# A change to a kernel

A Trainium2 kernel in Tile. Each change is traced through the code before it is run; then its result is given, and at the end why.

## The inputs

From the reference program:

~~~python
D_MODEL = 2048
BATCH = 1
SEQ = 256
DEPTH = 1
D_MIX = D_MODEL
D_MLSTM = D_MIX // 2
D_HGRN = D_MIX - D_MLSTM
M_HEADS = 4
M_DV = D_MLSTM // M_HEADS
M_DQK = M_DV // 2
H_HEADS = 8
H_DH = D_HGRN // H_HEADS
CONV_W = 4
CHUNK = 64
D_FF = int(math.ceil(8 * D_MODEL / 3 / 256)) * 256
N_MOD = 6
EPS = 1e-5
DEEPNORM_ALPHA = (2 * DEPTH) ** 0.25
DEEPNORM_BETA = (8 * DEPTH) ** -0.25
IN_COLS = (2 * M_HEADS * M_DQK,
           D_MLSTM,
           D_MLSTM,
           M_HEADS,
           M_HEADS,
           D_HGRN,
           D_HGRN,
           D_HGRN,
           D_HGRN)
D_IN = sum(IN_COLS)
SPLIT_IDX = tuple(int(s) for s in np.cumsum(IN_COLS)[:-1])
kernel_name = "hymba_mlstm_hgrn2_deepnorm_adaln"
_first_inputs = setup_inputs
_narrow_inputs = setup_inputs
~~~

The reference program's inputs, by name, type and shape:

~~~text
x: float32 [1, 256, 2048]
c: float32 [1, 2048]
w_mod: float32 [1, 2048, 12288]
b_mod: float32 [1, 12288]
w_in: float32 [1, 2048, 7176]
conv_w: float32 [1, 4, 1024]
conv_b: float32 [1, 1024]
b_igate: float32 [1, 4]
b_fgate: float32 [1, 4]
mlstm_norm_w: float32 [1, 1024]
hgrn_norm_w: float32 [1, 1024]
lb_logits: float32 [1, 1024]
w_out: float32 [1, 2048, 2048]
ln1_g: float32 [1, 2048]
ln1_b: float32 [1, 2048]
w_gate: float32 [1, 2048, 5632]
w_up: float32 [1, 2048, 5632]
w_down: float32 [1, 5632, 2048]
ln2_g: float32 [1, 2048]
ln2_b: float32 [1, 2048]
~~~

## The kernel

This version passes the check below. Parts that the changes do not touch are left out, as marked.

~~~python
import concourse.bass as bass
from concourse import mybir
F32 = mybir.dt.float32
F32R = mybir.dt.float32r
U8 = mybir.dt.uint8
AF = mybir.ActivationFunctionType
ALU = mybir.AluOpType
P = 128
T = 256
D = 2048
KT = D // P
DFF = 5632
FB = DFF // P
ALPHA = 2.0 ** 0.25
# ... lines 15 to 31 stand in the diff
        for c in range(2):
            plan.append((k, 1, SECT["fq"] + 1024 * c, 1024))
    def four(k0, s, c0):
        if s in "iv":
# ... lines 36 to 41 left out
    for s in ("v", "o"):
        for i in range(2):
            for g in range(NG):
                four(g * KG, s, SECT[s] + 512 * i)
    return plan
def build(nc, tc, d):
# ... lines 48 to 58 stand in the diff
        def A(dt=F32, n=2048, name="a"):
            cnt[0] += 1
            return big.tile([P, n], dt, tag="a", name=f"{name}{cnt[0]}")
        def M(n=1024, name="m"):
            cnt[0] += 1
            return med.tile([P, n], F32, tag="m", name=f"{name}{cnt[0]}")
        def ps():
            cnt[0] += 1
            return psp.tile([P, 512], F32, tag="ps", name=f"ps{cnt[0]}")
        def S(n, tag, p=P, bufs=None, dt=F32):
# ... lines 69 to 121 stand in the diff
            tt(lo, src, hi.bitcast(F32), ALU.subtract)
        def pair(n):
            return [A(F32R, name=f"{n}h{i}") for i in range(2)], [A(F32R, name=f"{n}l{i}") for i in range(2)]
        def kt(tiles, k):
            t = tiles[k // 8]
            return t[:, (k % 8) * T : (k % 8) * T + T]
# ... lines 128 to 137 left out
        def gA(banks, h, l, nk, n, uh, ul, k0, first, last):
            for t in range(2):
                o = banks[t][:, :n]
                for k in range(nk):
                    w = slice(k * n, k * n + n)
                    a = kt(uh, k0 + k)[:, t * P : t * P + P]
                    b = kt(ul, k0 + k)[:, t * P : t * P + P]
                    mm(o, a, h[:, w], start=first and k == 0, stop=False, skip_group_check=True)
# ... lines 146 to 154 stand in the diff
            if s == "fq":
                o = acc["q" if i < 4 else "f"][:, (i % 4) * 512 : (i % 4) * 512 + 512]
            elif s == "i":
                o = acc["i"][:, i[1] * 1024 + i[0] * 512 : i[1] * 1024 + i[0] * 512 + 512]
# ... lines 159 to 162 left out
            else:
                tt(o, b, o, ALU.add)
        wi = [0]
        def next_win():
            i = wi[0]
# ... lines 168 to 185 stand in the diff
            evac(0, "fq", i, fqb[i])
        def four(s, banks, k0, first, last):
            for c, (h, l) in enumerate(next_win()):
                if s in "iv":
                    gA(banks, h, l, 2, 512, uh, ul, k0 + 2 * c, first and c == 0, last and c == 1)
                else:
                    gB(banks[c : c + 1], h, l, 4, 256, uh, ul, k0, first, last)
                yield c
        def group_tile(g, s, i):
            banks = [ps(), ps()]
# ... lines 196 to 201 stand in the diff
        def full_k(s, i, out):
            banks = [ps(), ps()]
            for g in range(NG):
                for _ in four(s, banks, g * KG, g == 0, g == NG - 1):
                    yield
            for j, b in enumerate(banks):
# ... lines 208 to 224 stand in the diff
        lb, lnm = lbt[:, 16:24], lbt[:, 24:32]
        yy = {}
        def lower_bound():
            e, pr = lbt[:, 0:8], lbt[:, 8:16]
            tt(e, pc("lb", 0, 8), pc("lb", 0, 8), ALU.subtract)
            act(e, e, AF.Exp)
            nc.vector.reciprocal(pr, e)
            tt(pr, pr, e, ALU.mult)
            tt(lb, pr, pr, ALU.subtract)
            act(lnm, lb, AF.Ln, scale=-1.0, bias=1.0)
        def hgrn(hf):
            W = 1024
            hs = slice(hf * W, hf * W + W)
            q, f, gg, iv = acc["q"][:, hs], acc["f"][:, hs], acc["g"][:, hs], acc["i"]
# ... lines 239 to 242 left out
            ls = M(name="ls")
# ... lines 244 to 247 left out
            for h in range(4):
                sl = slice(h * T, h * T + T)
                act(t2[:, sl], t2[:, sl], AF.Ln, scale=lb[:, 4 * hf + h : 4 * hf + h + 1], bias=1.0)
            yield
            lf = M(name="lf")
            tt(lf, ls, t2, ALU.add)
# ... lines 254 to 269 stand in the diff
            cm = S(T, "cm", bufs=1)
            def blocks(l, r):
                o = ps()
                for i in range(8):
# ... lines 274 to 286 left out
            for li, c in enumerate(LEVELS):
# ... lines 288 to 292 left out
                tt(v(w, 0), v(kb, 0), ref, ALU.add)
                tt(v(w, 1), v(b, 1), ref, ALU.subtract)
                act(w, w, AF.Exp)
                tt(v(w, 1), v(w, 1), v(q, 1), ALU.mult)
# ... lines 297 to 319 stand in the diff
            c4 = lambda t: t.rearrange("p (h c t) -> p h c t", h=4, c=4)
            for c in range(3):
                tt(c4(ke)[:, :, c, :], c4(kb)[:, :, c, :], c4(b)[:, :, c, 63:64].broadcast_to([P, 4, 64]), ALU.add)
            act(c4(ke)[:, :, 0:3, :], c4(ke)[:, :, 0:3, :], AF.Exp)
            act(c4(qe)[:, :, 1:4, :], c4(b)[:, :, 1:4, :], AF.Exp)
            e3 = S(8, "eb").rearrange("p (h c) -> p h c", h=4)
            nc.vector.tensor_copy(e3, c4(qe)[:, :, 1:3, 63])
            tt(c4(qe)[:, :, 1:4, :], c4(qe)[:, :, 1:4, :], c4(q)[:, :, 1:4, :], ALU.mult)
            yield
            o = ps()
# ... lines 330 to 345 stand in the diff
                o = ps()
# ... lines 347 to 359 stand in the diff
                for j in range(2):
                    h = 2 * hp + j
                    stt(rs[:, j * T : j * T + T], rs[:, j * T : j * T + T], pc("hn", 4 * hf + h), gg[:, h * T : h * T + T], ALU.mult, ALU.mult)
# ... lines 363 to 397 stand in the diff
            stt(row(1), row(1), 0.0, row(2), ALU.min, ALU.subtract)
            nc.gpsimd.memset(row(3), 1.0)
            nc.vector.tensor_tensor_scan(row(4), row(3), row(1), 0.0, ALU.mult, ALU.add)
            tt(row(0), row(0), row(4), ALU.subtract)
            nc.vector.tensor_tensor_scan(row(5), row(3), row(0), 0.0, ALU.mult, ALU.max)
            tt(row(4), row(4), row(5), ALU.add)
            ts(row(6), row(5), -1.0, None, ALU.mult)
            act(row(7), row(4), AF.Exp, scale=-1.0)
            o = ps()
            for t in range(2):
# ... lines 408 to 552 stand in the diff
                act(rs, rs, AF.Exp, scale=-0.5)
                return mu, rs
        n1 = Norm(z, xa, lambda k: col(2, k), None)
# ... lines 556 to 590 stand in the diff
        n2 = None
        wd = 0
        for half in range(2):
# ... lines 594 to 600 stand in the diff
            j0 = 0
            if half == 0:
# ... lines 603 to 608 stand in the diff
                            wsl = slice(j * P, j * P + P)
# ... lines 610 to 617 stand in the diff
                bank = ps()
                for w in range(2):
                    o = bank[:, w * T : w * T + T]
                    for c, (h, l) in enumerate(wtile(d["wg2"][(half * HB + j - 8) * 2 + w])):
                        for k in range(8):
                            wsl = slice(k * P, k * P + P)
                            kk = 8 * c + k
                            mm(o, h[:, wsl], kt(u2h, kk), start=kk == 0 and w == 0, stop=False, skip_group_check=True)
# ... lines 626 to 655 stand in the diff
def lay(x, c, w_mod, b_mod, w_in, conv_w, conv_b, b_igate, b_fgate, mlstm_norm_w, hgrn_norm_w, lb_logits, w_out, ln1_g, ln1_b, w_gate, w_up, w_down, ln2_g, ln2_b):
    import numpy as np
    def tile(w, k0, nk, c0, n):
# ... lines 659 to 678 stand in the diff
    a["wd"] = np.stack([np.concatenate([tile(wd, 22 * half + k0, nk, j * P, 256)] + [np.zeros((P, 512), np.float32)] * (nk == 6), axis=1) for half in range(2) for j in range(0, KT, 2) for k0, nk in ((0, 8), (8, 8), (16, 6))])
    kc = np.zeros((P, NCST), np.float32)
    s = np.arange(P)
# ... lines 682 to 686 left out
    a["kc"] = kc
    mk = np.zeros((P, 160), np.float32)
    for i, cc in enumerate((1, 2, 4, 8, 16)):
# ... lines 690 to 695 stand in the diff
    import concourse.bacc as bacc
    import concourse.tile as tile
    from concourse.bass_utils import run_bass_kernel_spmd as run
# ... lines 699 to 707 left out
~~~

## The check

Each version is built for the chip and then run in the instruction-level simulator with its race detector on. The run must end, and the outputs must be finite and agree with the reference within bounds. A version can fail by a data race, a semaphore race, a deadlock, NaN or inf, wrong values, a read of memory that it has not written, or a refusal by the build. The simulator fills memory that was never written with NaN and refuses most reads of bytes that still belong to an earlier tile. Tile gives a tile its slot at its first write; tiles of one tag take their slots in the order in which the code first writes them, while other ready work may be reordered; a deadlock over slots is found when the kernel is built.

## Change 1, to the kernel above

~~~diff
--- before.py
+++ after.py
@@ -15,17 +15,21 @@
 EPS = 1e-5
 LEVELS = (2, 4, 8, 16, 32)
 SECT = {"fq": 3080, "qk": 0, "i": 5128, "g": 6152, "v": 1024, "o": 2048}
-GROUP_TILES = [("fq", 0), ("fq", 1), ("fq", 2), ("fq", 3), ("qk", 0), ("qk", 1), ("i", 0), ("i", 1), ("g", 0), ("g", 1)]
+GROUP_TILES = [("fq", 0), ("fq", 1), ("fq", 2), ("fq", 3), ("qk", 0), ("qk", 1), ("g", 0), ("g", 1), ("i", 0), ("i", 1)]
 NG = 4
 KG = KT // NG
 PK = {}
 _at = 0
-for _n, _w in (("bmod", 96), ("cw", 32), ("cb", 8), ("mn", 8), ("hn", 8), ("lb", 8), ("l1g", 16), ("l1b", 16), ("l2g", 16), ("l2b", 16), ("big", 1), ("bfg", 1)):
+for _n, _w in (("bmod", 96), ("cw", 32), ("cb", 8), ("mn", 8), ("hn", 8), ("lb", 8), ("l1g", 16), ("l1b", 16), ("l2g", 16), ("l2b", 16), ("big", 1), ("bfg", 1), ("c", 16)):
     PK[_n] = (_at, _at + _w)
     _at += _w
 NPK = _at
 CST = {"ident": (0, 128), "diag": (128, 160), "causal": (160, 544), "none": (544, 544)}
 NCST = 544
+PE_SECT = (2,)
+DVE_SECT = ()
+RATE = (1.2, 1.2, 1.2)
+CFG = dict(big=12, med=9, wr=5, mr=3, wh=3, wl=3, s5=3, t=4)
 def win_plan():
     plan = []
     for k in range(KG):
@@ -48,11 +52,12 @@
     from contextlib import ExitStack
     with ExitStack() as ctx:
         cst = ctx.enter_context(tc.tile_pool(name="cst", bufs=1))
-        wr = ctx.enter_context(tc.tile_pool(name="wr", bufs=3))
-        wh = ctx.enter_context(tc.tile_pool(name="wh", bufs=3))
-        wl = ctx.enter_context(tc.tile_pool(name="wl", bufs=3))
-        big = ctx.enter_context(tc.tile_pool(name="big", bufs=12))
-        med = ctx.enter_context(tc.tile_pool(name="med", bufs=9))
+        wr = ctx.enter_context(tc.tile_pool(name="wr", bufs=CFG["wr"]))
+        wh = ctx.enter_context(tc.tile_pool(name="wh", bufs=CFG["wh"]))
+        wl = ctx.enter_context(tc.tile_pool(name="wl", bufs=CFG["wl"]))
+        mr = ctx.enter_context(tc.tile_pool(name="mr", bufs=CFG["mr"]))
+        big = ctx.enter_context(tc.tile_pool(name="big", bufs=CFG["big"]))
+        med = ctx.enter_context(tc.tile_pool(name="med", bufs=CFG["med"]))
         sm = ctx.enter_context(tc.tile_pool(name="sm", bufs=2))
         psp = ctx.enter_context(tc.tile_pool(name="psp", bufs=8, space=bass.MemoryType.PSUM))
         cnt = [0]
@@ -69,53 +74,103 @@
             cnt[0] += 1
             kw = {} if bufs is None else {"bufs": bufs}
             return sm.tile([p, n], dt, tag=tag, name=f"{tag}{cnt[0]}", **kw)
+        sets = {AF.Exp: "natural_log_exp_and_others", AF.Ln: "natural_log_exp_and_others", AF.Silu: "silu_and_others", AF.Sigmoid: "sigmoid_and_others"}
+        table = {"set": None, "load": None, "used": []}
+        order = mybir.DependencyInfo(mybir.DependencyClass.NoSync, mybir.DependencyReason.DATA)
+        def use_set(f):
+            if table["set"] == sets[f]:
+                return
+            load = nc.scalar.preload_act_table_set(sets[f]).ins
+            for i in table["used"]:
+                tc.add_manual_dep(load, i.name, order, reason="table")
+            table.update(set=sets[f], load=load, used=[])
         def act(out, in_, f, **kw):
-            nc.scalar.activation(out, in_, f, **kw)
+            if f in sets:
+                use_set(f)
+            i = nc.scalar.activation(out, in_, f, **kw).ins
+            if f in sets:
+                tc.add_manual_dep(i, table["load"].name, order, reason="table")
+                table["used"].append(i)
         tt = nc.vector.tensor_tensor
         ts = nc.vector.tensor_scalar
         stt = nc.vector.scalar_tensor_tensor
         mm = nc.tensor.matmul
         cb = A(name="cb")
-        nc.sync.dma_start(cb, d["c"].broadcast_to([P, D]))
+        crow = M(name="crow")
+        nc.sync.dma_start(crow[0:1], d["c"][:, 0:1024])
+        nc.sync.dma_start(crow[64:65], d["c"][:, 1024:2048])
         pk = cst.tile([P, NPK], F32, name="pk")
         nc.sync.dma_start(pk, d["pk"])
         kc = cst.tile([P, NCST], F32, name="kc")
         mk = cst.tile([P, 160], U8, name="mk")
-        xT = [A(name="xT") for _ in range(2)]
         def pc(n, i=0, w=1):
             return pk[:, PK[n][0] + i : PK[n][0] + i + w]
         ident = kc[:, 0:128]
         eps = cst.tile([P, 1], F32, name="eps")
         nc.gpsimd.memset(eps, EPS)
         ones = {}
-        for n in (128, 256, 1024, 2048):
+        for n in (128, 256, 768, 2048):
             ones[n] = cst.tile([P, P], F32, name=f"ones{n}")
             nc.gpsimd.memset(ones[n], 1.0 / n)
         one = cst.tile([P, P], F32, name="one1")
         nc.gpsimd.memset(one, 1.0)
-        act(cb, cb, AF.Silu)
+        for i in range(4):
+            o = ps()
+            p0 = 64 * (i // 2)
+            mm(o, one[p0 : p0 + 1, :], crow[p0 : p0 + 1, 512 * (i % 2) : 512 * (i % 2) + 512], start=True, stop=True)
+            act(cb[:, 512 * i : 512 * i + 512], o, AF.Silu)
         init = cst.tile([P, 96], F32, name="init")
         nc.vector.tensor_copy(init, pc("bmod", 0, 96))
         for s in (1, 2, 4, 5):
-            ts(init[:, 16 * s : 16 * s + 16], pc("bmod", 16 * s, 16), 1.0, None, ALU.add) if s != 3 else None
+            ts(init[:, 16 * s : 16 * s + 16], pc("bmod", 16 * s, 16), 1.0, None, ALU.add)
+        ca = cst.tile([P, 16], F32, name="ca")
+        act(ca, pc("c", 0, 16), AF.Silu)
         modc = cst.tile([P, 96], F32, name="modc")
         def mod(j):
-            t = wr.tile([P, 2048], F32, tag="w", name=f"m{j}")
-            nc.sync.dma_start(t, d["wmod"][j])
-            nc.vector.tensor_tensor_reduce(t, t, cb, 1.0, init[:, j : j + 1], ALU.mult, ALU.add, modc[:, j : j + 1])
+            a = S(1, "ma", bufs=4)
+            for w in range(2):
+                t = mr.tile([P, 1024], F32, tag="m", name=f"m{j}_{w}")
+                nc.sync.dma_start(t, d["wmod"][2 * j + w])
+                i0, o = (init[:, j : j + 1], a) if w == 0 else (a, modc[:, j : j + 1])
+                nc.vector.tensor_tensor_reduce(t, t, cb[:, 1024 * w : 1024 * w + 1024], 1.0, i0, ALU.mult, ALU.add, o)
+                yield
+        def run(gen):
+            for _ in gen:
+                pass
+        def mod_pe(i, s):
+            acc = psp.tile([P, 512], F32, tag="ps", name=f"mp{s}")
+            for k in range(KT):
+                for w in range(2):
+                    t = mr.tile([P, 1024], F32, tag="m", name=f"mk{s}_{k}_{w}")
+                    nc.sync.dma_start(t, d["wmk"][2 * (KT * i + k) + w])
+                    for j in range(4):
+                        q = slice(32 * j, 32 * j + 32)
+                        mm(acc[q, T * w : T * w + T], ca[:, k : k + 1].broadcast_to([P, 32]), t[:, T * j : T * j + T], start=k == 0 and w == 0, stop=k == KT - 1, tile_position=(0, 32 * j), skip_group_check=True)
+                    if k < KT - 1 or w == 0:
+                        yield
+            row = S(512, "s5", bufs=CFG["s5"])
+            act(row, acc, AF.Copy)
+            o = ps()
+            for j in range(4):
+                nc.tensor.transpose(o[:, P * j : P * j + P], row[:, P * j : P * j + P], ident)
+            for w in range(2):
+                for e in range(2):
+                    c = slice(16 * s + 8 * w + e, 16 * s + 8 * w + 8, 2)
+                    a = P * (2 * w + e)
+                    tt(modc[:, c], o[:, a : a + P : 32], init[:, c], ALU.add)
+            yield
         def col(s, k):
             return modc[:, 16 * s + k : 16 * s + k + 1]
         def wtile(src, n=2048, cut=1024):
-            cnt[0] += 1
-            r = wr.tile([P, 2048], F32, tag="w", name=f"wr{cnt[0]}")
-            nc.sync.dma_start(r[:, :n], src)
             for a in range(0, n, cut):
                 m = min(cut, n - a)
                 cnt[0] += 1
+                r = wr.tile([P, 1024], F32, tag="w", name=f"wr{cnt[0]}")
+                nc.sync.dma_start(r[:, :m], src[a // cut][:, :m])
                 h = wh.tile([P, 1024], F32R, tag="h", name=f"wh{cnt[0]}")
-                act(h[:, :m], r[:, a : a + m], AF.Copy)
+                act(h[:, :m], r[:, :m], AF.Copy)
                 l = wl.tile([P, 1024], F32R, tag="l", name=f"wl{cnt[0]}")
-                tt(l[:, :m], r[:, a : a + m], h[:, :m].bitcast(F32), ALU.subtract)
+                tt(l[:, :m], r[:, :m], h[:, :m].bitcast(F32), ALU.subtract)
                 yield h, l
         def split(hi, lo, src):
             act(hi, src, AF.Copy)
@@ -146,9 +201,13 @@
                     mm(o, a, l[:, w], start=False, stop=False, skip_group_check=True)
                     mm(o, b, h[:, w], start=False, stop=last and k == nk - 1, skip_group_check=True)
         uh, ul = pair("u")
+        xt = {}
         def make_u(k):
-            u = S(T, "t", bufs=3)
-            ts(u, kt(xT, k), col(1, k), col(0, k), ALU.mult, ALU.add)
+            u = S(T, "t", bufs=CFG["t"])
+            if k % 4 == 0:
+                xt["t"] = M(name="xT")
+                nc.sync.dma_start(xt["t"], d["x"][k // 4])
+            act(u, xt["t"][:, (k % 4) * T : (k % 4) * T + T], AF.Identity, scale=col(1, k), bias=col(0, k))
             split(kt(uh, k), kt(ul, k), u)
         acc = {"q": A(name="q"), "f": A(name="f"), "i": A(name="i"), "g": A(name="g"), "qk": A(name="qk")}
         def evac(g, s, i, b):
@@ -168,18 +227,15 @@
             wi[0] += 1
             return wtile(d["win"][i])
         for k in range(KG):
-            mod(16 + k)
-            mod(k)
+            run(mod(16 + k))
+            run(mod(k))
+            make_u(k)
             if k == 0:
-                for i in range(2):
-                    nc.sync.dma_start(xT[i], d["x"][i])
+                fqb = [ps() for _ in range(8)]
                 nc.sync.dma_start(kc, d["kc"])
                 mf = M(160, name="mf")
                 nc.sync.dma_start(mf, d["mk"])
                 nc.vector.tensor_copy(mk, mf)
-            make_u(k)
-            if k == 0:
-                fqb = [ps() for _ in range(8)]
             for c, (h, l) in enumerate(next_win()):
                 gB(fqb[4 * c : 4 * c + 4], h, l, 1, 1024, uh, ul, k, k == 0, k == KG - 1)
         for i in range(8):
@@ -196,6 +252,7 @@
             for c in four(s, banks, g * KG, True, True):
                 if s != "i":
                     evac(g, s, 2 * i + c, banks[c])
+                yield
             if s == "i":
                 for j in range(2):
                     evac(g, s, (i, j), banks[j])
@@ -208,17 +265,31 @@
                 if s == "v":
                     act(out[:, j * 1024 + i * 512 : j * 1024 + i * 512 + 512], b, AF.Copy)
                 else:
-                    act(out[:, i * 1024 + j * 512 : i * 1024 + j * 512 + 512], b, AF.Sigmoid)
-        for g in range(NG):
-            mods = [] if g == NG - 1 else [m for k in range((g + 1) * KG, (g + 2) * KG) for m in (("m", 16 + k), ("m", k), ("u", k))]
+                    act(out[:, i * 1024 + j * 512 : i * 1024 + j * 512 + 512], b, AF.Copy)
+        def kgroup(g):
+            todo = []
+            if g < NG - 1:
+                for k in range((g + 1) * KG, (g + 2) * KG):
+                    todo += [mod(16 + k), mod(k), k]
             tiles = GROUP_TILES[4:] if g == 0 else GROUP_TILES
-            done = 0
-            for n, (s, i) in enumerate(tiles):
-                group_tile(g, s, i)
-                upto = len(mods) * (n + 1) // len(tiles)
-                for what, j in mods[done:upto]:
-                    mod(j) if what == "m" else make_u(j)
-                done = upto
+            n, done, total = 0, 0, 5 * KG if todo else 0
+            def more(upto):
+                nonlocal done
+                while done < upto:
+                    if isinstance(todo[0], int):
+                        make_u(todo.pop(0))
+                        done += 1
+                    elif next(todo[0], 0) is None:
+                        done += 1
+                    else:
+                        todo.pop(0)
+            for s, i in tiles:
+                for _ in group_tile(g, s, i):
+                    n += 1
+                    more(total * n // (2 * len(tiles)))
+                    yield s, i
+        for g in range(NG - 1):
+            run(kgroup(g))
         def v3(t, h=8):
             return t.rearrange("p (h t) -> p h t", h=h)
         lbt = S(32, "lbt", bufs=1)
@@ -254,16 +325,14 @@
             b = M(name="b")
             nc.vector.tensor_tensor_scan(b, rm, lf, 0.0, ALU.mult, ALU.add)
             yield
-            kb = M(name="kb")
-            tt(f, f, b, ALU.add)
             for h in range(4):
                 sl = slice(h * T, h * T + T)
-                stt(kb[:, sl], ls[:, sl], lnm[:, 4 * hf + h : 4 * hf + h + 1], f[:, sl], ALU.add, ALU.subtract)
-            act(q, q, AF.Silu)
+                stt(ls[:, sl], ls[:, sl], lnm[:, 4 * hf + h : 4 * hf + h + 1], f[:, sl], ALU.add, ALU.subtract)
+            kb = M(name="kb")
+            tt(kb, ls, b, ALU.subtract)
+            act(ls, ls, AF.Exp)
+            kk = ls
             yield
-            kk = M(name="kk")
-            tt(kk, kb, b, ALU.add)
-            act(kk, kk, AF.Exp)
             act(lf, lf, AF.Exp)
             tt(lf, q, lf, ALU.mult)
             yield
@@ -297,23 +366,25 @@
                 if c < 32:
                     merge(blocks(w, w), li + 1)
                     if c == 16:
-                        AT = sm.tile([P, 1536], F32, tag="at", name=f"AT{hf}", bufs=1)
-                        nc.gpsimd.memset(AT, 0.0)
-                        A4 = AT.rearrange("p (h s t) -> p h s t", h=4, s=3)
-                        c4 = cm.rearrange("p (h s t) -> p h s t", h=4, s=2)
-                        for j in range(4):
-                            pr = slice(32 * j, 32 * j + 32)
-                            act(A4[pr, :, 0:3:2, 32 * j : 32 * j + 32], c4[pr], AF.Copy)
+                        AT = [M(768, name="AT") for _ in range(2)]
+                        A4 = [t.rearrange("p (h s t) -> p h s t", h=2, s=3) for t in AT]
+                        c4 = cm.rearrange("p (g h s t) -> p g h s t", g=2, h=2, s=2)
+                        for e in range(2):
+                            nc.gpsimd.memset(AT[e], 0.0)
+                            for j in range(4):
+                                pr = slice(32 * j, 32 * j + 32)
+                                act(A4[e][pr, :, 0:3:2, 32 * j : 32 * j + 32], c4[pr, e], AF.Copy)
                 else:
                     o = ps()
                     for i in range(8):
                         for m in range(2):
                             a = i * P + 64 * m
                             mm(o[64 * m : 64 * m + 32, 32 * i : 32 * i + 32], w[:, a : a + 32], w[:, a + 32 : a + 64], start=True, stop=True, tile_position=(0, 64 * m), skip_group_check=True)
-                    o4 = o[:, :T].rearrange("p (h s t) -> p h s t", h=4, s=2)
+                    o4 = o[:, :T].rearrange("p (g h s t) -> p g h s t", g=2, h=2, s=2)
                     for m in range(2):
                         pr = slice(64 * m, 64 * m + 32)
-                        act(A4[pr, :, 0:3:2, 64 * m + 32 : 64 * m + 64], o4[pr], AF.Copy)
+                        for e in range(2):
+                            act(A4[e][pr, :, 0:3:2, 64 * m + 32 : 64 * m + 64], o4[pr, e], AF.Copy)
                 yield
             ke = M(name="ke")
             qe = M(name="qe")
@@ -330,16 +401,17 @@
             for i in range(8):
                 a = i * P
                 mm(o[0:64, 64 * i : 64 * i + 64], ke[:, a : a + 64], qe[:, a + 64 : a + 128], start=True, stop=True, skip_group_check=True)
-            act(A4[0:64, :, 0:3:2, 64:128], o[0:64].rearrange("p (h s t) -> p h s t", h=4, s=2), AF.Copy)
+            for e in range(2):
+                act(A4[e][0:64, :, 0:3:2, 64:128], o[0:64, T * e : T * e + T].rearrange("p (h s t) -> p h s t", h=2, s=2), AF.Copy)
             tt(c4(ke)[:, :, 0, :], c4(ke)[:, :, 0, :], e3[:, :, 0:1].broadcast_to([P, 4, 64]), ALU.mult)
             tt(c4(qe)[:, :, 3, :], c4(qe)[:, :, 3, :], e3[:, :, 1:2].broadcast_to([P, 4, 64]), ALU.mult)
             o = ps()
             for i in range(4):
                 a = i * T
                 mm(o[:, P * i : P * i + P], ke[:, a : a + P], qe[:, a + P : a + T], start=True, stop=True, skip_group_check=True)
-            act(A4[:, :, 1, :], o.rearrange("p (h t) -> p h t", h=4), AF.Copy)
+            for e in range(2):
+                act(A4[e][:, :, 1, :], o[:, T * e : T * e + T].rearrange("p (h t) -> p h t", h=2), AF.Copy)
             yield
-            act(gg, gg, AF.Silu)
             if hf == 0:
                 yy["h1"], yy["l1"] = A(F32R, name="yh"), A(F32R, name="yl")
             for hp in range(2):
@@ -347,13 +419,13 @@
                 for j in range(2):
                     h = 2 * hp + j
                     vc = (4 * hf + h) * P
-                    mm(o[:, j * T : j * T + T], iv[:, vc : vc + P], AT[:, h * 384 : h * 384 + 256], start=j == 0, stop=False, skip_group_check=True)
-                    mm(o[:, j * T + P : j * T + T], iv[:, 1024 + vc : 1024 + vc + P], AT[:, h * 384 + 256 : h * 384 + 384], start=False, stop=True, skip_group_check=True)
-                sq = S(512, "s5", bufs=3)
+                    mm(o[:, j * T : j * T + T], iv[:, vc : vc + P], AT[hp][:, j * 384 : j * 384 + 256], start=j == 0, stop=False, skip_group_check=True)
+                    mm(o[:, j * T + P : j * T + T], iv[:, 1024 + vc : 1024 + vc + P], AT[hp][:, j * 384 + 256 : j * 384 + 384], start=False, stop=True, skip_group_check=True)
+                sq = S(512, "s5", bufs=CFG["s5"])
                 act(sq, o, AF.Square)
                 m = ps()
                 mm(m, ones[128], sq, start=True, stop=True)
-                rs = S(512, "s5", bufs=3)
+                rs = S(512, "s5", bufs=CFG["s5"])
                 act(rs, m, AF.Ln, bias=eps)
                 act(rs, rs, AF.Exp, scale=-0.5)
                 tt(rs, o, rs, ALU.mult)
@@ -363,35 +435,23 @@
                 o = slice(hf * W + hp * 512, hf * W + hp * 512 + 512)
                 split(yy["h1"][:, o], yy["l1"][:, o], rs)
                 yield
-        V = A(name="v")
-        O = A(name="o")
         gt = {}
         def gates():
-            raw = M(128, name="wg")
+            raw = M(576, name="wg")
             nc.sync.dma_start(raw, d["wg"])
-            h = S(128, "wgh", bufs=1, dt=F32R)
-            l = S(128, "wgl", bufs=1, dt=F32R)
+            h = wh.tile([P, 1024], F32R, tag="h", name="wgh")[:, :576]
+            l = wl.tile([P, 1024], F32R, tag="l", name="wgl")[:, :576]
             split(h, l, raw)
-            g = S(16, "gtok", bufs=1)
-            for t in range(2):
-                o = ps()
-                gt_ = o[:, :8]
-                for k in range(KT):
-                    w = slice(8 * k, 8 * k + 8)
-                    a = kt(uh, k)[:, t * P : t * P + P]
-                    b = kt(ul, k)[:, t * P : t * P + P]
-                    mm(gt_, a, h[:, w], start=k == 0, stop=False, skip_group_check=True)
-                    mm(gt_, a, l[:, w], start=False, stop=False, skip_group_check=True)
-                    mm(gt_, b, h[:, w], start=False, stop=k == KT - 1, skip_group_check=True)
-                act(g[:, 8 * t : 8 * t + 8], gt_, AF.Copy)
             o = ps()
-            for t in range(2):
-                for w in range(2):
-                    nc.tensor.transpose(o[:4, w * T + t * P : w * T + t * P + P], g[:, 8 * t + 4 * w : 8 * t + 4 * w + 4], ident)
-            r = A(name="grow")[:4]
-            row = lambda i: r[:, i * T : i * T + T]
-            act(row(0), o[:4, 0:T], AF.Identity, bias=pc("big")[:4])
-            act(row(1), o[:4, T : 2 * T], AF.Identity, bias=pc("bfg")[:4])
+            for k in range(KT):
+                w = slice(36 * k, 36 * k + 36)
+                mm(o[:36, :T], h[:, w], kt(uh, k), start=k == 0, stop=False, skip_group_check=True)
+                mm(o[:36, :T], h[:, w], kt(ul, k), start=False, stop=False, skip_group_check=True)
+                mm(o[:36, :T], l[:, w], kt(uh, k), start=False, stop=k == KT - 1, skip_group_check=True)
+            r0, r1 = M(name="grow")[:4], M(name="grow")[:4]
+            row = lambda i: (r0 if i < 4 else r1)[:, (i % 4) * T : (i % 4) * T + T]
+            act(row(0), o[:4, :T], AF.Identity, bias=pc("big")[:4])
+            act(row(1), o[32:36, :T], AF.Identity, bias=pc("bfg")[32:36])
             act(row(2), row(1), AF.Abs)
             act(row(2), row(2), AF.Exp, scale=-1.0)
             act(row(2), row(2), AF.Ln, bias=1.0)
@@ -408,145 +468,201 @@
                 nc.tensor.transpose(o[:, 4 * t : 4 * t + 4], row(0)[:, t * P : t * P + P], ident[:4, :4])
             a = S(8, "acol", bufs=1)
             act(a, o[:, :8], AF.Copy)
-            gt["a"], gt["rows"] = a, r[:, 6 * T : 8 * T]
+            gt["a"], gt["rows"] = a, r1[:, 2 * T : 4 * T]
         def conv():
             x = acc["qk"]
-            y = A(name="cv")
             for b in range(8):
                 o = b * T
-                act(y[:, o : o + T], x[:, o : o + T], AF.Identity, scale=pc("cw", 24 + b), bias=pc("cb", b))
+                y = S(T, "t", bufs=CFG["t"])
+                act(y, x[:, o : o + T], AF.Identity, scale=pc("cw", 24 + b), bias=pc("cb", b))
                 for j in (2, 1, 0):
                     s = 3 - j
-                    stt(y[:, o + s : o + T], x[:, o : o + T - s], pc("cw", 8 * j + b), y[:, o + s : o + T], ALU.mult, ALU.add)
-                if b % 4 == 3:
+                    stt(y[:, s:], x[:, o : o + T - s], pc("cw", 8 * j + b), y[:, s:], ALU.mult, ALU.add)
+                act(x[:, o : o + T], y, AF.Silu)
+                if b % 2:
                     yield
-            act(y, y, AF.Silu)
-            gt["qk"] = y
-            yield
-        def mlstm():
-            qk = gt["qk"]
-            yy["h0"], yy["l0"] = A(F32R, name="yh"), A(F32R, name="yl")
+        def mlstm_p():
+            qk = acc["qk"]
+            gt["pr"] = A(name="pr")
             for h in range(4):
                 q = qk[:, h * T : h * T + T]
                 k = qk[:, 1024 + h * T : 1024 + h * T + T]
+                pr = gt["pr"][:, 384 * h : 384 * h + 384]
                 bm = ps()
-                mm(bm, ident[:4, h : h + 1].broadcast_to([4, P]), gt["rows"], start=True, stop=True)
-                pr = S(512, "s5", bufs=3)
+                mm(bm[:, :T], ident[:4, h : h + 1].broadcast_to([4, P]), gt["rows"][:, :T], start=True, stop=True)
                 tt(pr[:, 0:T], bm[:, 0:T], kc[:, 160 : 160 + T], ALU.add)
-                tt(pr[:, T : T + P], bm[:, P:T], kc[:, 160 + T : 160 + T + P], ALU.add)
+                tt(pr[:, T:], bm[:, P:T], kc[:, 160 + T : 160 + T + P], ALU.add)
                 act(pr[:, 0:T], pr[:, 0:T], AF.Exp, bias=gt["a"][:, h : h + 1])
-                act(pr[:, T : T + P], pr[:, T : T + P], AF.Exp, bias=gt["a"][:, 4 + h : 5 + h])
-                em = S(T, "t", bufs=3)
+                act(pr[:, T:], pr[:, T:], AF.Exp, bias=gt["a"][:, 4 + h : 5 + h])
                 s = ps()
                 mm(s[:, 0:T], k[:, 0:P], q, start=True, stop=True, skip_group_check=True)
                 mm(s[:, T : T + P], k[:, P:T], q[:, P:T], start=True, stop=True, skip_group_check=True)
-                stt(pr[:, :384], s[:, :384], P ** -0.5, pr[:, :384], ALU.mult, ALU.mult)
+                stt(pr, s[:, :384], P ** -0.5, pr, ALU.mult, ALU.mult)
                 yield
+        def b2(ap):
+            return ap.rearrange("p (o t) -> p o t", o=1).broadcast_to([P, 2, T])
+        def d3(t):
+            return t.rearrange("p (o t) -> p o t", o=2)
+        def mlstm_n():
+            gt["hm"] = A(name="hm")
+            for h in range(4):
+                pr = gt["pr"][:, 384 * h : 384 * h + 384]
+                hh = gt["hm"][:, 512 * h : 512 * h + 512]
                 dn = ps()
                 mm(dn[:, 0:T], one, pr[:, 0:T], start=True, stop=False, skip_group_check=True)
                 mm(dn[:, P:T], one, pr[:, T : T + P], start=False, stop=True, skip_group_check=True)
+                mm(dn[:, T:], ident[:4, h : h + 1].broadcast_to([4, P]), gt["rows"][:, T:], start=False, stop=True, skip_group_check=True)
                 nm = ps()
                 for j in range(2):
                     c = h * T + j * P
                     mm(nm[:, j * T : j * T + T], V[:, c : c + P], pr[:, 0:T], start=j == 0, stop=False, skip_group_check=True)
                     mm(nm[:, j * T + P : j * T + T], V[:, 1024 + c : 1024 + c + P], pr[:, T : T + P], start=False, stop=True, skip_group_check=True)
+                em = S(T, "t", bufs=CFG["t"])
                 act(em, dn[:, 0:T], AF.Abs)
-                tt(em, bm[:, T : 2 * T], em, ALU.max)
+                tt(em, dn[:, T:], em, ALU.max)
                 nc.vector.reciprocal(em, em)
-                hh = S(512, "s5", bufs=3)
-                b2 = lambda ap: ap.rearrange("p (o t) -> p o t", o=1).broadcast_to([P, 2, T])
-                d3 = lambda t: t.rearrange("p (o t) -> p o t", o=2)
                 tt(d3(hh), d3(nm), b2(em), ALU.mult)
+                yield
                 mu = ps()
                 mm(mu[:, :T], ones[256], hh[:, :T], start=True, stop=False, skip_group_check=True)
                 mm(mu[:, :T], ones[256], hh[:, T:], start=False, stop=True, skip_group_check=True)
                 tt(d3(hh), d3(hh), b2(mu[:, :T]), ALU.subtract)
-                sq = S(512, "s5", bufs=3)
+                sq = S(512, "s5", bufs=CFG["s5"])
                 act(sq, hh, AF.Square)
-                vr = ps()
-                mm(vr[:, :T], ones[256], sq[:, :T], start=True, stop=False, skip_group_check=True)
-                mm(vr[:, :T], ones[256], sq[:, T:], start=False, stop=True, skip_group_check=True)
-                rs = S(T, "t", bufs=3)
-                act(rs, vr[:, :T], AF.Ln, bias=eps)
+                mm(mu[:, T:], ones[256], sq[:, :T], start=False, stop=False, skip_group_check=True)
+                mm(mu[:, T:], ones[256], sq[:, T:], start=False, stop=True, skip_group_check=True)
+                rs = S(T, "t", bufs=CFG["t"])
+                act(rs, mu[:, T:], AF.Ln, bias=eps)
                 act(rs, rs, AF.Exp, scale=-0.5)
                 tt(d3(hh), d3(hh), b2(rs), ALU.mult)
-                for j in range(2):
-                    b = 2 * h + j
-                    stt(hh[:, j * T : j * T + T], hh[:, j * T : j * T + T], pc("mn", b), O[:, b * T : b * T + T], ALU.mult, ALU.mult)
-                o = slice(h * 512, h * 512 + 512)
-                split(yy["h0"][:, o], yy["l0"][:, o], hh)
                 yield
+        def mlstm_f():
+            yy["h0"], yy["l0"] = A(F32R, name="yh"), A(F32R, name="yl")
+            for b in range(8):
+                o = slice(b * T, b * T + T)
+                stt(gt["hm"][:, o], gt["hm"][:, o], pc("mn", b), O[:, o], ALU.mult, ALU.mult)
+                if b % 2:
+                    o = slice(b * T - T, b * T + T)
+                    split(yy["h0"][:, o], yy["l0"][:, o], gt["hm"][:, o])
         def step(gen):
             return next(gen, 0) is None
         from itertools import chain
+        gt["x"] = 0
         rm = M(name="rm")
         nc.gpsimd.memset(rm, 1.0)
         nc.gpsimd.memset(rm.rearrange("p (c t) -> p c t", t=64)[:, :, 0:1], 0.0)
-        lower_bound()
+        modq = chain(*[mod_pe(PE_SECT.index(s), s) if s in PE_SECT else chain(*[mod(16 * s + k) for k in range(16)]) for s in (2, 4)])
+        credit = [0.0]
+        def mods_some(a):
+            credit[0] += a
+            while credit[0] >= 1:
+                credit[0] -= 1
+                next(modq, 0)
         hg = chain(hgrn(0), hgrn(1))
-        cv = conv()
-        gates()
-        step(cv)
-        for s, out in (("v", V), ("o", O)):
-            for i in range(2):
-                for _ in full_k(s, i, out):
-                    step(hg)
-                    if s == "v":
-                        step(cv)
-        while step(cv):
+        def ml_early():
+            yield from mlstm_p()
+        me = ml_early()
+        for s, i in kgroup(NG - 1):
+            mods_some(RATE[0])
+            if s == "qk" and "silu" not in gt:
+                gt["silu"] = 1
+                act(acc["q"], acc["q"], AF.Silu)
+                lower_bound()
+                gates()
+            if s in ("qk", "g"):
+                step(hg)
+            if s == "i":
+                if "silu" in gt:
+                    del gt["silu"]
+                    for _ in conv():
+                        pass
+                    act(acc["g"], acc["g"], AF.Silu)
+                step(hg)
+                step(me)
+        V = A(name="v")
+        for i in range(2):
+            for _ in full_k("v", i, V):
+                step(hg)
+                step(me)
+                mods_some(RATE[1])
+        while step(me):
             pass
+        mn = mlstm_n()
+        O = A(name="o")
+        for i in range(2):
+            for _ in full_k("o", i, O):
+                step(hg)
+                step(mn)
+                mods_some(RATE[1])
         while step(hg):
             pass
+        while step(mn):
+            pass
+        act(O, O, AF.Sigmoid)
+        use_set(AF.Exp)
+        mlstm_f()
         wo = [0]
         def next_wo():
             i = wo[0]
             wo[0] += 1
             return wtile(d["wo"][i])
         xa = [A(name="xa") for _ in range(2)]
-        for i in range(2):
-            nc.sync.dma_start(xa[i], d["x"][i])
-            act(xa[i], xa[i], AF.Copy, scale=ALPHA)
-        ml = mlstm()
-        mods = [m for s in (2, 3, 4) for m in range(16 * s, 16 * s + 16)]
+        for i in range(4):
+            o = xa[i // 2][:, 1024 * (i % 2) : 1024 * (i % 2) + 1024]
+            nc.sync.dma_start(o, d["x"][i])
+            act(o, o, AF.Copy, scale=ALPHA)
         z = [A(name="z") for _ in range(2)]
         def b8(ap, n=8):
             return ap.rearrange("p (o t) -> p o t", o=1).broadcast_to([P, n, T])
         class Norm:
             def __init__(self, z, base, gcol, sqb):
                 self.z, self.base, self.gcol, self.sqb = z, base, gcol, sqb
-                self.ss = self.mu = None
+                self.todo = []
                 self.n = 0
             def put(self, b, bank):
                 for j in range(2):
                     o = kt(self.z, b + j)
                     stt(o, bank[:, j * T : j * T + T], self.gcol(b + j), kt(self.base, b + j), ALU.mult, ALU.add)
-                if b + 2 == 8:
-                    s = ps()
-                    for k in range(8):
-                        mm(s[:, :T], ones[1024], kt(self.z, k), start=k == 0, stop=k == 7, skip_group_check=True)
-                    sh = S(T, "nsh", bufs=1)
-                    act(sh, s[:, :T], AF.Copy)
-                    tt(v3(self.z[0]), v3(self.z[0]), b8(sh), ALU.subtract)
-                    tt(v3(self.base[1]), v3(self.base[1]), b8(sh), ALU.subtract)
+                if b == 4:
+                    self.todo.append(self.shift)
+                if b == 6:
+                    self.shifted()
                     for k in range(0, 8, 2):
-                        self.square(k)
-                    self.mu = ps()
+                        self.todo.append(lambda k=k: self.sums(k))
                 if b >= 8:
-                    self.square(b)
+                    self.todo.append(lambda: self.sums(b))
+            def tick(self):
+                for f in self.todo:
+                    f()
+                self.todo = []
+            def shift(self):
+                s = ps()
+                for k in range(6):
+                    mm(s[:, :T], ones[768], kt(self.z, k), start=k == 0, stop=k == 5, skip_group_check=True)
+                self.sh = M(T, name="nsh")
+                act(self.sh, s[:, :T], AF.Copy)
+            def shifted(self):
+                for t in (self.z[0], self.base[1]):
+                    for i in range(0, 2048, 512):
+                        v = v3(t[:, i : i + 512], 2)
+                        tt(v, v, b8(self.sh, 2), ALU.subtract)
+            def sums(self, b):
+                if b == 0:
+                    self.mu, self.ss = ps(), ps()
+                if b >= 6:
                     for j in range(2):
-                        mm(self.mu[:, :T], ones[2048], kt(self.z, b + j), start=b + j == 8, stop=b + j == 15, skip_group_check=True)
+                        mm(self.mu[:, :T], ones[2048], kt(self.z, b + j), start=b + j == 6, stop=b + j == 15, skip_group_check=True)
+                self.square(b)
             def square(self, k):
-                q = S(512, "s5", bufs=3)
+                q = S(512, "s5", bufs=CFG["s5"])
                 act(q, self.z[k // 8][:, (k % 8) * T : (k % 8) * T + 512], AF.Square)
-                if self.ss is None:
-                    self.ss = ps()
                 for j in range(2):
                     mm(self.ss[:, :T], ones[2048], q[:, j * T : j * T + T], start=self.n == 0, stop=self.n == 15, skip_group_check=True)
                     self.n += 1
             def done(self):
-                mu = S(T, "nmu", bufs=1)
+                mu = M(T, name="nmu")
                 act(mu, self.mu[:, :T], AF.Copy)
-                rs = S(T, "nrs", bufs=1)
+                rs = M(T, name="nrs")
                 act(rs, self.mu[:, :T], AF.Square)
                 tt(rs, self.ss[:, :T], rs, ALU.subtract)
                 act(rs, rs, AF.Ln, bias=eps)
@@ -556,35 +672,32 @@
         for half in range(2):
             banks = [ps() for _ in range(4)]
             for part in range(2):
-                if part == 1 and half == 0:
-                    while step(ml):
-                        pass
                 for c in range(4):
                     for w, (h, l) in enumerate(next_wo()):
                         gB([banks[c]], h, l, 4, 256, [yy[f"h{1 - part}"]], [yy[f"l{1 - part}"]], 4 * w, part == 0 and w == 0, part == 1 and w == 1)
-                    if part == 0 and half == 0:
-                        step(ml)
-                        step(ml)
-                    for _ in range(3):
-                        if mods:
-                            mod(mods.pop(0))
+                        mods_some(RATE[2])
+                    n1.tick()
                     if part == 1:
                         n1.put(half * 8 + c * 2, banks[c])
+        run(modq)
+        n1.tick()
         mu, rs = n1.done()
+        use_set(AF.Silu)
         u2h, u2l = pair("w")
         sc = cst.tile([P, 64], F32, name="sc")
         Ac, Bc, Ag, Ab = (sc[:, 16 * i : 16 * i + 16] for i in range(4))
         tt(Ac, pc("l1g", 0, 16), modc[:, 64:80], ALU.mult)
         tt(Bc, pc("l1b", 0, 16), modc[:, 64:80], ALU.mult)
-        tt(Bc, Bc, modc[:, 48:64], ALU.add)
+        tt(init[:, 48:64], init[:, 48:64], Bc, ALU.add)
         ts(Ag, pc("l1g", 0, 16), ALPHA, None, ALU.mult)
         ts(Ab, pc("l1b", 0, 16), ALPHA, None, ALU.mult)
-        for k in range(KT):
+        def make_u2(k):
+            run(mod(48 + k))
             zk = kt(z, k)
             tt(zk, zk, mu, ALU.subtract)
             tt(zk, zk, rs, ALU.mult)
-            u = S(T, "t", bufs=3)
-            act(u, zk, AF.Identity, scale=Ac[:, k : k + 1], bias=Bc[:, k : k + 1])
+            u = S(T, "t", bufs=CFG["t"])
+            act(u, zk, AF.Identity, scale=Ac[:, k : k + 1], bias=col(3, k))
             split(kt(u2h, k), kt(u2l, k), u)
         HB = FB // 2
         mods = list(range(80, 96))
@@ -594,7 +707,7 @@
             hh = [A(F32R, name="hh") for _ in range(3)]
             hl = [A(F32R, name="hl") for _ in range(3)]
             def swi(j, bank):
-                s = S(T, "t", bufs=3)
+                s = S(T, "t", bufs=CFG["t"])
                 act(s, bank[:, 0:T], AF.Silu)
                 tt(s, s, bank[:, T : 2 * T], ALU.mult)
                 split(kt(hh, j), kt(hl, j), s)
@@ -603,6 +716,7 @@
                 j0 = 8
                 banks = [ps() for _ in range(8)]
                 for k in range(KT):
+                    make_u2(k)
                     for w, (h, l) in enumerate(wtile(d["wf"][k])):
                         for j in range(8):
                             o = banks[j][:, w * T : w * T + T]
@@ -610,8 +724,6 @@
                             mm(o, h[:, wsl], kt(u2h, k), start=k == 0 and w == 0, stop=False, skip_group_check=True)
                             mm(o, h[:, wsl], kt(u2l, k), start=False, stop=False, skip_group_check=True)
                             mm(o, l[:, wsl], kt(u2h, k), start=False, stop=k == KT - 1, skip_group_check=True)
-                    if mods:
-                        mod(mods.pop(0))
                 for j in range(8):
                     swi(j, banks[j])
             for j in range(j0, HB):
@@ -626,30 +738,36 @@
                             mm(o, h[:, wsl], kt(u2l, kk), start=False, stop=False, skip_group_check=True)
                             mm(o, l[:, wsl], kt(u2h, kk), start=False, stop=kk == KT - 1, skip_group_check=True)
                 swi(j, bank)
+                for _ in range(2):
+                    if mods:
+                        run(mod(mods.pop(0)))
                 if half == 0 and j < 16:
                     for k in (2 * j - 16, 2 * j - 15):
                         ts(kt(z, k), kt(z, k), Ag[:, k : k + 1], Ab[:, k : k + 1], ALU.mult, ALU.add)
             if half:
+                use_set(AF.Exp)
                 n2 = Norm(z, z, lambda k: col(5, k), None)
             for b in range(0, KT, 2):
                 bank = ps()
                 for k0, nk in ((0, 8), (8, 8), (16, 6)):
-                    for c, (h, l) in enumerate(wtile(d["wd"][wd][:, : nk * 256], nk * 256)):
+                    for c, (h, l) in enumerate(wtile(d["wd"][wd], nk * 256)):
                         m = min(4, nk - 4 * c)
                         gB([bank], h, l, m, 256, hh, hl, k0 + 4 * c, k0 + c == 0, k0 + 4 * c + m == HB)
                     wd += 1
                 if half:
+                    n2.tick()
                     n2.put(b, bank)
                 else:
                     for j in range(2):
                         stt(kt(z, b + j), bank[:, j * T : j * T + T], col(5, b + j), kt(z, b + j), ALU.mult, ALU.add)
+        n2.tick()
         mu, rs = n2.done()
         for k in range(0, KT, 2):
             zz = z[k // 8][:, (k % 8) * T : (k % 8) * T + 512]
             z3 = zz.rearrange("p (o t) -> p o t", o=2)
             tt(z3, z3, b8(mu, 2), ALU.subtract)
             tt(z3, z3, b8(rs, 2), ALU.mult)
-            o = S(512, "s5", bufs=3)
+            o = S(512, "s5", bufs=CFG["s5"])
             for j in range(2):
                 act(o[:, j * T : j * T + T], zz[:, j * T : j * T + T], AF.Identity, scale=pc("l2g", k + j), bias=pc("l2b", k + j))
             nc.sync.dma_start(d["out"][:, k * T : k * T + 512], o)
@@ -659,20 +777,22 @@
         return w[k0 * P : (k0 + nk) * P, c0 : c0 + n].reshape(nk, P, n).transpose(1, 0, 2).reshape(P, nk * n)
     def cols(v):
         return v.reshape(-1, P).T
-    def few(v):
-        return np.concatenate([v.reshape(-1, 1), np.zeros((P - v.size, 1), np.float32)])
+    def few(v, at):
+        return np.concatenate([np.zeros((at, 1), np.float32), v.reshape(-1, 1), np.zeros((P - at - v.size, 1), np.float32)])
     wm, wi, wo, wg, wu, wd = w_mod[0], w_in[0], w_out[0], w_gate[0], w_up[0], w_down[0]
     a = {}
     a["c"] = c.reshape(1, D)
-    a["wmod"] = np.ascontiguousarray(wm.T).reshape(96, P, D)
-    a["x"] = x[0].T.reshape(2, 8, P, T).transpose(0, 2, 1, 3).reshape(2, P, 2048)
+    a["wmod"] = np.ascontiguousarray(wm.T).reshape(96, P, 2, 1024).transpose(0, 2, 1, 3).reshape(192, P, 1024)
+    a["wmk"] = np.concatenate([wm[:, s * D : s * D + D].reshape(KT, P, 2, 1024).transpose(0, 2, 1, 3).reshape(2 * KT, P, 1024) for s in PE_SECT] or [wm[:1, :1].reshape(1, 1, 1)])
+    a["x"] = x[0].T.reshape(4, 4, P, T).transpose(0, 2, 1, 3).reshape(4, P, 1024)
     a["pk"] = np.concatenate(
-        [cols(b_mod), cols(conv_w), cols(conv_b), cols(mlstm_norm_w), cols(hgrn_norm_w), cols(lb_logits), cols(ln1_g), cols(ln1_b), cols(ln2_g), cols(ln2_b), few(b_igate), few(b_fgate)],
+        [cols(b_mod), cols(conv_w), cols(conv_b), cols(mlstm_norm_w), cols(hgrn_norm_w), cols(lb_logits), cols(ln1_g), cols(ln1_b), cols(ln2_g), cols(ln2_b), few(b_igate, 0), few(b_fgate, 32), cols(c)],
         axis=1,
     )
     pl = win_plan()
     a["win"] = np.stack([np.concatenate([tile(wi, *p), tile(wi, *q)], axis=1) for p, q in zip(pl[::2], pl[1::2])])
-    a["wg"] = tile(wi, 0, KT, 3072, 8)
+    z = np.zeros((D, 28), np.float32)
+    a["wg"] = tile(np.concatenate([wi[:, 3072:3076], z, wi[:, 3076:3080]], axis=1), 0, KT, 0, 36)
     a["wo"] = np.stack([tile(wo, 8 - 8 * part, 8, 1024 * half + 256 * i, 256) for half in range(2) for part in range(2) for i in range(4)])
     a["wf"] = np.stack([np.concatenate([tile(wg, k, 1, 0, 1024), tile(wu, k, 1, 0, 1024)], axis=1) for k in range(KT)])
     a["wg2"] = np.stack([tile(w, 0, KT, j * P, P) for j in range(8, FB) for w in (wg, wu)])
@@ -690,6 +810,8 @@
         ss, t = (s % 32)[:, None], np.arange(32)[None, :]
         mk[:, 32 * i : 32 * i + 32] = (ss // (2 * cc) == t // (2 * cc)) & (ss % (2 * cc) < cc) & (t % (2 * cc) >= cc)
     a["mk"] = mk
+    for k in ("win", "wo", "wf", "wg2", "wd"):
+        a[k] = a[k].reshape(-1, P, 2, 1024).transpose(0, 2, 1, 3)
     return {k: np.ascontiguousarray(v) for k, v in a.items()}
 def kernel(**inputs):
     import numpy as np
~~~

### Trace

1. Hunks in order.
   - Constants: `GROUP_TILES` runs g before i; `PK` gains `c`; `CFG` sets the pools.
   - `wr`/`wh`/`wl` tiles are 4 KiB; `mr` is new.
   - `act` gains table loads and NoSync edges.
   - `cb` comes from K=1 matmuls off `crow`. `mod` is split into two halves, and `mod_pe` handles section 2. `wtile` loads half tiles.
   - `make_u` loads quarter tiles of x through tag "m". `kgroup` becomes a generator.
   - hgrn: `kk` aliases `ls`; `AT` is two "m" tiles.
   - `gates` uses a 36-column stationary. conv works in place. mlstm is split into p/n/f.
   - The driver interleaving, `Norm`, `make_u2`, the FFN mods and the host layouts change.

2. Is `cb` right? `crow[0:1]` and `crow[64:65]` are loaded by DMA. For i=0..3, p0 = 0,0,64,64 and the columns are 0,512,0,512. `one` is memset before it is read. Each output is a whole bank with `start=True`. Both operands start at partition 0 or both at 64, which are legal row positions. All 2048 columns of `cb` are written before `mod` reads them.

3. Does `mod_pe` map columns correctly? Column 1024w+256j+t lands in quadrant j at 256w+t. The first matmul of each quadrant (k=0, w=0) has start, which per the Trainium skill's PSUM page clears the whole bank for that quadrant. So w=1 overwrites at k=0 and accumulates later. Transpose block 2w+e, column 32j, holds feature block 8w+2j+e. The destination slice starts at 8w+e with step 2, giving four columns. `init` for section 2 has the +1. The mapping closes.

4. Is section 2 ready for `n1.put`? `mod_pe` yields 31+1 = 32 times. `kgroup(3)` gives 20 yields × 1.2 = 24 credits, and v gives 16 × 1.2 = 19.2, so it ends during v. Section 4 is finished by `run(modq)`, before `Ac` reads it. Section 3 is made per k in `make_u2`, with `l1b*modc4` already added into `init`, so the bias equals the old `Bc`.

5. Does `kgroup` finish u? Per k there are 2+2+1 counted units, so 20 in total. `more` reaches 20 at the last yield and the last unit is `make_u`. An exhausted generator is popped without being counted. Groups 1 to 3 find their u complete.

6. Gates: 16×36 = 576 columns. Input-gate rows are 0..3 and forget-gate rows are 32..35, matching `few(b_fgate, 32)`. The read `o[32:36]` starts on a quadrant. `rows` is `r1[:, 2T:4T]`, rows 6 and 7. mlstm_p takes row 6 and mlstm_n takes row 7 into `dn[:, T:]`, where the bits were cleared by `start=True` on the same bank.

7. hgrn algebra: the old kb was ls+lnm−f−b and kk was kb+b. The new ls is ls+lnm−f, kb is ls−b, and kk is exp(ls). `f` is no longer updated and has no later printed reader. The `AT` halves split four heads as 2×2; `o[.., T*e]` picks heads 2e and 2e+1. Correct.

8. Does hgrn(0) read `iv` before it is written? hg gets 8 steps in qk and g, then 4 in i. The `iv` read lies after at least 11 printed yields, so at step 12 or later. Heads 0..3 use the columns of tile ("i", 0), evacuated before step 11. `acc["g"]` receives its Silu at the first i yield. `acc["q"]` receives its Silu before the first hg step.

9. Slots of tag "a" (12). At the i tiles: cb, u×4, q, f, i, g, qk, pr = 11. Then yh and yl make 13 unless qk has been released. The fourth head of `mlstm_p` comes at the fourth i yield, after that yield's `step(hg)`. With exactly 11 yields before the yh write, step 12 would need slot 13 while qk's reader comes later. One yield among the left-out hgrn lines (240-247, or 274-286 around the first merge) moves yh to step 13, past the last qk read. Those lines are not printed; the printed ones do not establish a deadlock.

10. Next, V is first written after eight v yields, at hg step 20. Live then: cb, u×4, q, i, g, pr, yh, yl = 11, provided hgrn(1) has passed its last `f` read. With one hidden yield, hgrn(0) has 14, so hgrn(1) has run 6 steps and `f` was read at 4 or so. V is the twelfth. By step 28 hgrn(1) ends, freeing q, i, g for hm and O.

11. FFN: cb, z×2, u2×4, plus two hh and two hl at j=8, is 11. Mods 80..95 end at j=15. hh[2] and hl[2] start at j=16, with cb released: 12. It fits exactly.

12. Tag "m" (9): the peak in hgrn is rm, r1, b, kb, AT×2, ke, qe = 8. PSUM: n1 holds 4 banks, mu and ss, so 6. The wf loop takes 8 after `done` has read mu and ss. `fqb` takes 8 after the `cb` banks are read.

13. SBUF bytes: wr 20480, mr 12288, wh 12288, wl 12288, big 98304, med 36864 = 192512. sm: t 4096, s5 6144, cm 1024, small tags about 350. cst: pk 968, kc 2176, mk 160, ones 2560, init/modc 768, sc 256, ca and eps about 100. The total is about 211,100 against about 208 KiB. It is close but fits.

14. `Norm`: shift averages k 0..5 with 1/768 after put(4), and put(6) runs before `shifted`. All of z[0] and base[1] are shifted, for n2 as well, where base[1] is z[1]. Blocks 0..5 then sum to zero, so mu over k 6..15 is the mean. Squares count 16 with start at 0 and stop at 15.

15. Conv in place: each block reads only its own 256 columns before overwriting them. The host reshape to [N,2,P,1024] matches `src[a // cut]`; the last wd part takes 512 of the second half. Table edges run from older uses to the load and from the load to later uses, in code order.

16. Weighing: no certain fault appears. The riskiest new access is the yh/yl write into the 12 "a" slots near the last qk read. It rests on a hidden yield; the exact fits of steps 10 and 11 hold with one. The forecast is a pass, with a slot deadlock as the main alternative.

Verdict before the run: it passes the check (chance of passing: 72 in 100).

### Result

The version passed the check.

## Why change 1 passed

A near version deadlocked:

~~~text
DeadlockException: Deadlock detected!
Tile hl478_5996 (needed by I-8418, InstTensorTensor from kernel.py::177) is waiting for a slot of tag 'a' of pool 'big' (bufs=12); all of that tag's slots are held by cb1_82, hh473_5991, hh474_5992, hh475_5993, hl476_5994, hl477_5995, wh0469_5981, wh1470_5982, wl0471_5983, wl1472_5984, z412_4919, z413_4920.
Tile t648_8946 (needed by I-8947, InstActivation from kernel.py::90) is waiting for a slot of tag 't' of pool 'sm' (bufs=4); all of that tag's slots are held by t620_8414, t627_8547, t634_8680, t641_8813.
[cut]
~~~

From that version to this one:

~~~diff
--- before.py
+++ after.py
@@ -739,6 +739,7 @@
                             mm(o, l[:, wsl], kt(u2h, kk), start=False, stop=kk == KT - 1, skip_group_check=True)
                 swi(j, bank)
-                if mods:
-                    run(mod(mods.pop(0)))
+                for _ in range(2):
+                    if mods:
+                        run(mod(mods.pop(0)))
                 if half == 0 and j < 16:
                     for k in (2 * j - 16, 2 * j - 15):
~~~

The tight place is tag "a" (`big=12`) in the FFN. `cb` stays live until the last `mod(...)` of `mods = list(range(80, 96))`. With `z` (2) and the `u2` pairs (4), three `hh` and three `hl` make 12 without `cb` and 13 with it. The third pair is first written by `swi` at j=16, since `kt` takes `tiles[k // 8]`. `for _ in range(2):` runs two mods on each trip. Trips j=8..15 therefore run all 16, and `cb` has its last reader before `swi(16)`.

The near version ran one mod per trip. Mods 80..87 came before j=16, and 88..93 ran over j=16..21. Mods 94 and 95 fell in half 1, after the half-0 `wd` matmuls that read `hl[2]`. Its message shows this count: `cb1_82`, three `hh`, two `hl`, two `wh…`, two `wl…` and two `z` hold the 12 slots while `hl478_5996` waits. The likely cycle is that `cb` is freed only by later mods, and those stand behind work that needs `hl478_5996`. The cut message does not print that link. The deciding rule is Tile's slot allocation: a slot is taken at first write and freed after the tile's last access (here `cb`'s last reader), and the build deadlocks when that access stands behind work that needs the slot. The first half is the slot rule stated with the check. The release after the last reader is not stated there, but the message agrees with it, since it lists `cb1_82` among the holders.

On a chip. No chip run of this version is shown, and a pass in the simulator leaves that open.

The trace in hindsight. The forecast was right. Step 11 decided it: "Mods 80..95 end at j=15" and the 12 slots at j=16 both recount correctly, as 8 trips of 2 mods and 2+4+3+3 slots. Step 9 left a doubt about the `yh` write that rests on left-out hgrn lines, and step 10 assumed one hidden yield. The pass settles that no slot deadlock arises there, though not how many yields are hidden. Step 12's peak of 8 also leans on partly omitted lines. Step 16 ranked the `yh` write as riskiest, while the near version's run shows the `hl[2]` write was at least as exposed. The pass also settles the close space sum of step 13.

To carry over. When side work that reads a long-lived tile is spread over loop trips, count the trips until its last read. Compare that with the trip in which a new tile of the same tag is first written and the slots are full.
